# A change to a kernel

A Trainium2 kernel in Tile for eight cores. Each change is traced through the code before it is run; then its result is given, and at the end why.

## The reference

~~~python
import math
import jax, jax.numpy as jnp
from jax import lax
import numpy as np
D_MODEL = 2048
BATCH = 1
SEQ = 512
DEPTH = 1
EPS = 1e-6
MLA_HEADS = 8
QK_NOPE_DIM = 128
QK_ROPE_DIM = 64
V_HEAD_DIM = 128
QK_HEAD_DIM = QK_NOPE_DIM + QK_ROPE_DIM
Q_LORA_RANK = 512
KV_LORA_RANK = 512
MLA_WIDTH = MLA_HEADS * V_HEAD_DIM
CONV_GROUPS = 8
CONV_GROUP_DIM = 128
CONV_WIDTH = CONV_GROUPS * CONV_GROUP_DIM
MIX_WIDTH = MLA_WIDTH + CONV_WIDTH
CONV_KERNEL = 3
ROPE_THETA = 10000.0
Q_BLOCK = 128
IN_SPLITS = (Q_LORA_RANK, KV_LORA_RANK, QK_ROPE_DIM, CONV_WIDTH, CONV_WIDTH, CONV_WIDTH)
IN_WIDTH = sum(IN_SPLITS)
D_FF = 5632
kernel_name = "hymba_mla_shortconv_convffn_encoder_block"
def rmsnorm(x, g):
    xf = x.astype(jnp.float32)
    y = xf * lax.rsqrt(jnp.mean(xf * xf, axis=-1, keepdims=True) + EPS)
    return (y * g.astype(jnp.float32)).astype(x.dtype)
def conv3_centred(h, w):
    hp = jnp.pad(h, ((0, 0), (1, 1), (0, 0)))
    return hp[:, :-2] * w[0] + hp[:, 1:-1] * w[1] + hp[:, 2:] * w[2]
def rope_tables(seq, dim, dtype):
    pos = jnp.arange(seq, dtype=jnp.float32)
    inv_freq = 1.0 / (ROPE_THETA ** (jnp.arange(0, dim, 2, dtype=jnp.float32) / dim))
    ang = pos[:, None] * inv_freq[None, :]
    return jnp.cos(ang).astype(dtype), jnp.sin(ang).astype(dtype)
def apply_rope(x, cos, sin):
    half = x.shape[-1] // 2
    x1, x2 = x[..., :half], x[..., half:]
    c = cos[None, :, None, :]
    s = sin[None, :, None, :]
    return jnp.concatenate([x1 * c - x2 * s, x1 * s + x2 * c], axis=-1)
def dense_bidirectional_attention(q, k, v):
    b, s, h, dqk = q.shape
    dv = v.shape[-1]
    nb = s // Q_BLOCK
    scale = 1.0 / math.sqrt(dqk)
    qb = q.reshape(b, nb, Q_BLOCK, h, dqk).transpose(1, 0, 2, 3, 4)
    def one_block(q_blk):
        scores = jnp.einsum('bqhd,bkhd->bhqk', q_blk, k).astype(jnp.float32) * scale
        probs = jax.nn.softmax(scores, axis=-1).astype(v.dtype)
        return jnp.einsum('bhqk,bkhd->bqhd', probs, v)
    out = lax.map(one_block, qb)
    return out.transpose(1, 0, 2, 3, 4).reshape(b, s, h, dv)
def setup_float32(seed: int = 0) -> dict:
    key = jax.random.key(0)
    ks = jax.random.split(key, 20)
    f32 = jnp.float32
    def w(k, shape, fan_in):
        return jax.random.normal(k, shape, f32) * (fan_in ** -0.5)
    def gain(k, shape):
        return 1.0 + 0.02 * jax.random.normal(k, shape, f32)
    L = DEPTH
    return {
        "x": jax.random.normal(ks[0], (BATCH, SEQ, D_MODEL), f32),
        "attn_norm_g": gain(ks[1], (L, D_MODEL)),
        "w_in": w(ks[2], (L, D_MODEL, IN_WIDTH), D_MODEL),
        "q_a_norm_g": gain(ks[3], (L, Q_LORA_RANK)),
        "kv_a_norm_g": gain(ks[4], (L, KV_LORA_RANK)),
        "w_q_b": w(ks[5], (L, Q_LORA_RANK, MLA_HEADS * QK_HEAD_DIM), Q_LORA_RANK),
        "w_kv_b": w(ks[6], (L, KV_LORA_RANK, MLA_HEADS * (QK_NOPE_DIM + V_HEAD_DIM)), KV_LORA_RANK),
        "sc_conv_w": w(ks[7], (L, CONV_KERNEL, CONV_WIDTH), CONV_KERNEL),
        "out_norm_attn_g": gain(ks[8], (L, MLA_WIDTH)),
        "out_norm_conv_g": gain(ks[9], (L, CONV_WIDTH)),
        "w_o": w(ks[10], (L, MIX_WIDTH, D_MODEL), MIX_WIDTH),
        "ffn_norm_g": gain(ks[11], (L, D_MODEL)),
        "w_ffn_up": w(ks[12], (L, D_MODEL, 2 * D_FF), D_MODEL),
        "ffn_conv_w": w(ks[13], (L, CONV_KERNEL, 2 * D_FF), CONV_KERNEL),
        "ffn_conv_b": 0.01 * jax.random.normal(ks[14], (L, 2 * D_FF), f32),
        "w_ffn_down": w(ks[15], (L, D_FF, D_MODEL), D_FF),
        "final_norm_g": gain(ks[16], (D_MODEL,)),
    }
def reference_float32(x, attn_norm_g, w_in, q_a_norm_g, kv_a_norm_g, w_q_b, w_kv_b,
              sc_conv_w, out_norm_attn_g, out_norm_conv_g, w_o, ffn_norm_g,
              w_ffn_up, ffn_conv_w, ffn_conv_b, w_ffn_down, final_norm_g):
    b, s, _ = x.shape
    cos, sin = rope_tables(s, QK_ROPE_DIM, x.dtype)
    split_points = list(np.cumsum(IN_SPLITS)[:-1])
    for l in range(DEPTH):
        h = rmsnorm(x, attn_norm_g[l])
        z = h @ w_in[l]
        c_q, c_kv, k_rope, gate_b, gate_c, sc_h = jnp.split(z, split_points, axis=-1)
        q = (rmsnorm(c_q, q_a_norm_g[l]) @ w_q_b[l]).reshape(b, s, MLA_HEADS, QK_HEAD_DIM)
        q = jnp.concatenate([q[..., :QK_NOPE_DIM], apply_rope(q[..., QK_NOPE_DIM:], cos, sin)], axis=-1)
        kv = (rmsnorm(c_kv, kv_a_norm_g[l]) @ w_kv_b[l]).reshape(b, s, MLA_HEADS, QK_NOPE_DIM + V_HEAD_DIM)
        k_nope, v = kv[..., :QK_NOPE_DIM], kv[..., QK_NOPE_DIM:]
        k_pe = apply_rope(k_rope[:, :, None, :], cos, sin)
        k = jnp.concatenate([k_nope, jnp.broadcast_to(k_pe, (b, s, MLA_HEADS, QK_ROPE_DIM))], axis=-1)
        attn = dense_bidirectional_attention(q, k, v).reshape(b, s, MLA_WIDTH)
        y_conv = gate_b * conv3_centred(gate_c * sc_h, sc_conv_w[l])
        merged = jnp.concatenate([rmsnorm(attn, out_norm_attn_g[l]),
                                  rmsnorm(y_conv, out_norm_conv_g[l])], axis=-1)
        x = x + merged @ w_o[l]
        h = rmsnorm(x, ffn_norm_g[l])
        u = conv3_centred(h @ w_ffn_up[l], ffn_conv_w[l]) + ffn_conv_b[l]
        g, val = u[..., :D_FF], u[..., D_FF:]
        x = x + (jax.nn.silu(g) * val) @ w_ffn_down[l]
    return rmsnorm(x, final_norm_g)
_first_inputs = setup_float32
def setup_float32(seed=0):
    import zlib
    import numpy as np
    out = dict(_first_inputs(seed))
    spreads = {}
    factors = {'q_a_norm_g': 5.785,
     'kv_a_norm_g': 3.702,
     'out_norm_attn_g': 5.523,
     'out_norm_conv_g': 5.283,
     'ffn_norm_g': 5.075,
     'ffn_conv_b': 8.0,
     'final_norm_g': 2.907}
    for name, (base, spread) in spreads.items():
        noise = np.random.default_rng([zlib.crc32(name.encode()), seed]).standard_normal(out[name].shape)
        drawn = base * np.exp(spread * noise) if base else spread * noise
        out[name] = __import__('jax').numpy.asarray(drawn.astype(out[name].dtype))
    for name, factor in factors.items():
        out[name] = (out[name] * factor).astype(out[name].dtype)
    return out
_narrow_inputs = setup_float32
def setup_float32(seed=0):
    out = dict(_narrow_inputs(seed))
    wider = {'out_norm_attn_g': 3.41, 'out_norm_conv_g': 3.41, 'ffn_conv_b': 3.01, 'final_norm_g': 3.26}
    for name, times in wider.items():
        mean = out[name].mean()
        out[name] = (mean + times * (out[name] - mean)).astype(out[name].dtype)
    return out
_drawn_inputs = setup_float32
def setup_float32(seed=0):
    import zlib
    import numpy as np
    out = dict(_drawn_inputs(seed))
    spreads = {}
    factors = {}
    for name, (base, spread) in spreads.items():
        noise = np.random.default_rng([zlib.crc32(name.encode()), seed]).standard_normal(out[name].shape)
        drawn = base * np.exp(spread * noise) if base else spread * noise
        out[name] = __import__('jax').numpy.asarray(drawn.astype(out[name].dtype))
    for name, factor in factors.items():
        out[name] = (out[name] * factor).astype(out[name].dtype)
    return out
def setup_inputs():
    return {k: jnp.asarray(v).astype(jnp.bfloat16) for k, v in setup_float32(0).items()}
def reference(**inputs):
    out = reference_float32(**{k: v.astype(jnp.float32) for k, v in inputs.items()})
    return jax.tree.map(lambda v: v.astype(jnp.bfloat16), out)
~~~

## The kernel

This version passes the check below. Parts that the changes do not touch are left out, as marked.

~~~python
import math
import ml_dtypes
import numpy as np
from concourse import bass, mybir
BF = mybir.dt.bfloat16
F32 = mybir.dt.float32
HF = mybir.dt.float16
ACTF = mybir.ActivationFunctionType
OP = mybir.AluOpType
AX = mybir.AxisListType
PE = mybir.EngineType.PE
SP = mybir.EngineType.SP
EPS = 1e-6
S8 = ("core_a", "core_b", "hbm")
GROUPS = [list(range(8))]
NT = 4
def input_shard_spec():
    return {
# ... lines 19 to 21 left out
        "sc_conv_w": (None, None, S8),
        "out_norm_attn_g": (None, S8),
        "out_norm_conv_g": (None, S8),
        "w_o": (None, None, S8),
        "ffn_norm_g": (None, S8),
# ... lines 27 to 29 left out
def _tables():
    pos = np.arange(512, dtype=np.float32)
    inv = (1.0 / (10000.0 ** (np.arange(0, 64, 2, dtype=np.float32) / 64))).astype(np.float32)
    ang = pos[None, :] * inv[:, None]
    cos, sin = np.cos(ang), np.sin(ang)
    rope = np.concatenate([cos, cos, -sin, sin], axis=0)
    eye = np.eye(128, dtype=np.float32)
# ... lines 37 to 41 left out
def kernel(tc, ins, outs):
    nc = tc.nc
    out = outs[0]
    V, A, G, T = nc.vector, nc.scalar, nc.gpsimd, nc.tensor
    x = ins["x"]
    w_in = ins["w_in"]
    def dep(later, earlier):
        tc.add_manual_dep(
            later.ins,
            earlier.ins.name,
            mybir.DependencyInfo(mybir.DependencyClass.Sync, mybir.DependencyReason.DATA),
            reason="load order",
        )
    from contextlib import ExitStack
    with ExitStack() as es:
        cp = es.enter_context(tc.sbuf_pool(name="cp", bufs=1))
        ps = es.enter_context(tc.psum_pool(name="ps", bufs=1))
        es.enter_context(tc.manual_schedule(engines={PE, SP, mybir.EngineType.Activation, mybir.EngineType.DVE, mybir.EngineType.Pool}))
        def acc(name, dt=F32, n=512):
            return ps.tile([128, n], dt, name=name, tag="acc", bufs=6)
        def small(name, shape, dt=F32):
            return ps.tile(shape, dt, name=name, tag="small", bufs=2)
        tabb = cp.tile([128, 256], BF, name="tabb")
        eye = tabb[:, 0:128]
        dup = tabb[:, 128:256]
        ropet = cp.tile([128, 512], HF, name="ropet")
# ... lines 68 to 75 stand in the diff
        vec = cp.tile([128, 7], F32, name="vec")
        lvec = cp.tile([128, 8], F32, name="lvec")
        uvec = cp.tile([128, 48], F32, name="uvec")
        wo = cp.tile([128, 16, 256], BF, name="wo")
        UC = (256, 448)
        ug = [cp.tile([128, 16, c], BF, name=f"ug{i}") for i, c in enumerate(UC)]
        uv = [cp.tile([128, 16, c], BF, name=f"uv{i}") for i, c in enumerate(UC)]
# ... lines 83 to 89 stand in the diff
        q1 = p1.__enter__()
        xT = [q1.tile([128, 8, 256], BF, name=f"xT{i}") for i in range(4)]
        rC = q1.tile([128, 8, 66], BF, name="rC")
        xra = q1.tile([64, 8, 256], BF, name="xra")
        xr = q1.tile([128, NT, 256], BF, name="xr")
        xo2 = q1.tile([64, 2048], BF, name="xo2")
        wg = [q1.tile([128, 16, 128], BF, name=f"wg{i}") for i in range(2)]
        wq = q1.tile([128, 4, 256], BF, name="wq")
        wkv = q1.tile([128, 4, 256], BF, name="wkv")
        payx = [q1.tile([128, 256], BF, name=f"payx{i}") for i in range(4)]
# ... lines 100 to 116 stand in the diff
        csq = q1.tile([128, 512], BF, name="csq", tag="csq")
        qa_ = q1
        xo = qa_.tile([128, 1024], BF, name="xo", tag="xo")
        wc = qa_.tile([128, 16, 128], BF, name="wc", tag="wc")
        wkr = qa_.tile([128, 16, 128], BF, name="wkr", tag="wkr")
        sqj = qa_.tile([128, 1024], BF, name="sqj", tag="sqj")
        tab_np, rope_np = _tables()
# ... lines 124 to 131 stand in the diff
            return w_in[0, k0 * 128:k1 * 128, bass.ds(spid * 128 + off, 128)].rearrange("(k p) c -> p k c", p=128)
# ... lines 133 to 142 stand in the diff
            nc.sync.dma_start(out=urow[3 * h:3 * h + 3, :], in_=cw[h, :, bass.ds(spid * 704, 704)])
        nc.sync.dma_start(out=urow[6:8, :], in_=cb[:, bass.ds(spid * 704, 704)])
        V.memset(onesb[:], 1.0)
# ... lines 146 to 158 stand in the diff
            coll.wait_inc(coll.sems[i], inc, acquire=[dst])
            return coll.last_trigger
        P2 = "R p f -> S p R f"
        def rsqrt(dst, src):
            G.tensor_tensor(dst, src, mhalf[0:src.shape[0], 0:src.shape[-1]], OP.pow)
        def bc(name, r, dst, pool):
            hl = pool.tile([128, 2 * NT], BF, name=f"hl_{name}")
            hilo(hl[:], r, NT)
            for t in range(NT):
                for s in range(2):
                    T.matmul(dst[:, t * 128:(t + 1) * 128], hl[:, s * NT + t:s * NT + t + 1].to_broadcast([128, 128]), eye,
                             start=(s == 0), stop=(s == 1))
        pg = small("pg", [128, 16], BF)
        T.transpose(pg[:], garow[:], eye[0:16, 0:16])
        V.tensor_copy(ga[:], pg[:])
        for i in range(4):
            pt = acc(f"pt{i}", BF, 256)
            for b in range(2):
# ... lines 177 to 197 stand in the diff
        warm(4)
        mse = q1.tile([128, 1], F32, name="mse")
        V.tensor_copy(mse[:], pss[:])
        rxo = q1.tile([128, 1], F32, name="rxo")
        rsqrt(rxo[:], mse[:])
        V.tensor_copy(payc[:, 64:65], rxo[:])
        V.tensor_copy(payc[:, 65:66], rxo[:])
        prx = small("prx", [128, 64])
        T.matmul(prx[:], payc[0:64, 64:65].to_broadcast([64, 128]), eye[0:64, 0:64], start=True, stop=True)
        lastx = V.tensor_copy(payc[:, 0:64], prx[:])
        bcast(c1, 0, rC, payc, P2)
        d = nc.sync.dma_start(out=wkv[:], in_=ins["w_kv_b"][0].rearrange("(k p) c -> p k c", p=128))
        dep(d, lastx)
        nc.sync.dma_start(out=ropet[:], in_=rope_d[:, :])
        rxb = rC[:, :, 0:64]
        pl = small("pl", [128, 8], BF)
        T.transpose(pl[:], lrow[:], eye[0:8, 0:8])
        V.tensor_copy(lvec[:], pl[:])
        G.tensor_copy(gcol[:], lvec[:, bass.ds(gpid, 1)])
        goa, goc, gf = vec[:, 0:1], vec[:, 1:2], vec[:, 2:4]
# ... lines 218 to 237 stand in the diff
            lastc = V.scalar_tensor_tensor(
                pay1[:, hs].rearrange("p (r t) -> p r t", r=4), pc[h][:].rearrange("p (r t) -> p r t", r=4), gcol[:],
                rxb[:, 4 * h:4 * h + 4, :], OP.mult, OP.mult)
            bcast(c1, (1, 15)[h], r1[:, :, hs], pay1[:, hs], P2)
            A.activation(csq[:, hs], pc[h][:], ACTF.Square)
        d = nc.sync.dma_start(out=wkr[:, :, 0:64], in_=w_in[0, :, 1024:1088].rearrange("(k p) c -> p k c", p=128))
        dep(d, lastc)
# ... lines 245 to 254 stand in the diff
        nc.sync.dma_start(out=xo2[:], in_=x[0, :, :])
        nc.sync.dma_start(out=wg[0][:, 0:8, :], in_=win(1088 + 1024, 0, 8))
        pv = small("pv", [128, 7], BF)
        T.transpose(pv[:], vrow[:], eye[0:7, 0:7])
        V.tensor_copy(vec[:], pv[:])
        pz = {}
        def conv_mm(i, n0=0, n1=16):
            if i not in pz:
                pz[i] = acc(f"pz{i}")
            for n in range(n0, n1):
                k = n
                T.matmul(pz[i][:], wg[i][:, k, :], xk(k), start=(n == 0), stop=(n == 15))
        qb = q1
        qn = qb.tile([128, 512], HF, name="qn", tag="qn")
        qa = qb.tile([128, 512], HF, name="qa")
        kn = qb.tile([128, 512], HF, name="kn")
        vv = qb.tile([128, NT, 128], BF, name="vv")
        ssq = qb.tile([128, 2, NT], F32, name="ssq")
        ssq8 = ssq[:].rearrange("p a b -> p (a b)")
        rqk = qb.tile([128, 2, NT], F32, name="rqk")
        rqs = qb.tile([128, NT], F32, name="rqs")
# ... lines 276 to 278 left out
        for h in range(2):
            hs = slice(256 * h, 256 * h + 256)
            for k in range(4):
                T.matmul(pkn[:, hs], wkv[:, k, 0:128], r1[:, 4 + k, hs], start=(k == 0), stop=(k == 3))
            for t in (2 * h, 2 * h + 1):
                for k in range(4):
                    T.matmul(pvv[:, t * 128:(t + 1) * 128], r1[:, 4 + k, t * 128:(t + 1) * 128], wkv[:, k, 128:256],
                             start=(k == 0), stop=(k == 3))
        G.tensor_copy(ropeo[:], ropet[:, bass.ds(gpid * 64, 64)])
        V.tensor_tensor(roperx[:], ropeo[:], payc[:, 0:64], OP.mult)
        def q_stat(i):
            sumr(ssq[:, i, :], rs[:, 4 * i:4 * i + 4, :], NT)
            rsqrt(rqk[:, i, :], ssq[:, i, :])
        q_stat(1)
        V.tensor_copy(wkr[:, :, 64:96], wkr[:, :, 32:64])
        V.tensor_copy(wkr[:, :, 96:128], wkr[:, :, 0:32])
# ... lines 295 to 301 stand in the diff
        kro = q1.tile([128, 64], HF, name="kro")
        V.tensor_tensor(kro[:], pk[:], roperx[:], OP.mult)
        pk2 = small("pk2", [128, 64])
        T.matmul(pk2[:], dup, kro[:], start=True, stop=True)
        lastk = V.tensor_copy(payk[:], pk2[:])
        bcast(c1, 3, rk, payk, P2)
        q_stat(0)
        rkvb = qb.tile([128, 512], F32, name="rkvb", tag="rkvb")
        A.copy(rkvb[:], prkv[:])
        pqn = acc("pqn")
        for k in range(4):
            T.matmul(pqn[:], wq[:, k, 0:128], r1[:, k, :], start=(k == 0), stop=(k == 3))
        A.copy(qn[:], pqn[:])
        V.tensor_copy(wq[:, :, 192:224], wq[:, :, 160:192])
        V.tensor_copy(wq[:, :, 224:256], wq[:, :, 128:160])
        V.tensor_tensor(kn[:], pkn[:], rkvb[:], OP.mult)
# ... lines 318 to 320 left out
        V.tensor_scalar(rqs[:], rqk[:, 0, :], 1.0 / math.sqrt(192.0), None, OP.mult)
        for h in range(2):
            hs = slice(256 * h, 256 * h + 256)
            V.tensor_tensor(qa[:, hs], pqa[:, hs], rope[:, hs], OP.mult)
        for t in range(NT):
            A.activation(vv[:, t, :], pvv[:, t * 128:(t + 1) * 128], ACTF.Copy, scale=rkv[:, t:t + 1])
        G.tensor_tensor(rx2[:].rearrange("p (r t) -> p r t", r=8), rxb, rxb, OP.mult)
        inc = c1.remote_dma_broadcast_einops(xra[:], xo2[:], remote_sem=c1.sems[12], rearrange="R p (S c) -> S p R c")
        c1.wait_inc(c1.sems[12], inc, acquire=[xra[:]])
        w_up = ins["w_ffn_up"]
        def wup(base, c0, n):
            return w_up[0, :, bass.ds(spid * 704 + base + c0, n)].rearrange("(k p) c -> p k c", p=128)
        d = nc.sync.dma_start(out=wg[0][:, 8:16, :], in_=win(1088 + 1024, 8, 16))
        dep(d, lastk)
        nc.sync.dma_start(out=wg[1][:], in_=win(1088 + 2048))
        wg.append(q1.tile([128, 16, 128], BF, name="wg2", tag="wc"))
        nc.sync.dma_start(out=wg[2][:], in_=win(1088))
        nc.sync.dma_start(out=wo[:], in_=ins["w_o"][0].rearrange("(k p) c -> p k c", p=128))
        nc.sync.dma_start(out=ug[0][:], in_=wup(0, 0, 256))
        mx = qb.tile([128, NT], F32, name="mx")
        nb = qb.tile([128, NT], F32, name="nb")
        sm = qb.tile([128, NT], F32, name="sm")
        ri = qb.tile([128, NT], F32, name="ri")
        pr = [qb.tile([128, 512], BF, name=f"pr{t}") for t in range(NT)]
        pT = qb.tile([128, NT, 512], BF, name="pT", tag="wkr")
        def soft_a(t):
            ss = acc(f"ss{t}")
            c = slice(t * 128, (t + 1) * 128)
            T.matmul(ss[:], qn[:, c], kn[:], start=True, stop=False)
            T.matmul(ss[:], qa[:, c], rk[:].rearrange("p r c -> p (r c)"), start=False, stop=True)
            V.tensor_reduce(mx[:, t:t + 1], ss[:], AX.X, OP.max)
            V.scalar_tensor_tensor(nb[:, t:t + 1], mx[:, t:t + 1], -1.0, rqs[:, t:t + 1], OP.mult, OP.mult)
            A.activation(pr[t][:], ss[:], ACTF.Exp, bias=nb[:, t:t + 1], scale=rqs[:, t:t + 1],
                         accum_out=sm[:, t:t + 1])
        def soft_b(t):
            V.reciprocal(ri[:, t:t + 1], sm[:, t:t + 1])
            V.tensor_scalar(pr[t][:], pr[t][:], ri[:, t:t + 1], None, OP.mult)
# ... lines 358 to 366 left out
        zs0 = qb.tile([128, 512], F32, name="zs0", tag="rkvb")
        tp = qb.tile([128, 514], BF, name="tp")
        cu = qb.tile([128, 512], F32, name="cu")
        osq = qb.tile([128, 512], BF, name="osq")
        def pv_t(t):
            pp = acc("pp", BF, 512)
            for k in range(NT):
                T.transpose(pp[:, k * 128:(k + 1) * 128], pr[t][:, k * 128:(k + 1) * 128], eye)
            A.copy(pT[:, :, t * 128:(t + 1) * 128], pp[:].rearrange("p (k c) -> p k c", k=NT))
        def pv_a(h):
            po = acc("po", F32, 256)
            hs = slice(h * 256, (h + 1) * 256)
            for k in range(NT):
                T.matmul(po[:], vv[:, k, :], pT[:, k, hs], start=(k == 0), stop=(k == NT - 1))
            A.activation(osq[:, hs], po[:], ACTF.Square, scale=1024 ** -0.5)
            V.tensor_scalar(payo[h][:, 0:256], po[:], goa, None, OP.mult)
        def pv_b(h):
            pos = small("pos", [128, 2])
# ... lines 385 to 391 stand in the diff
        V.tensor_tensor(zs0[:], pz[0][:], rx2[:], OP.mult)
        pv_t(0)
        pv_t(1)
        conv_mm(1, 0, 4)
        pv_a(0)
        pv_t(2)
        pv_t(3)
        conv_mm(1, 4, 8)
        lasto = pv_b(0)
        pv_a(1)
        conv_mm(1, 8, 12)
        pv_b(1)
        conv_mm(1, 12, 16)
        V.memset(tp[:, 0:1], 0.0)
        V.memset(tp[:, 513:514], 0.0)
        V.tensor_tensor(tp[:, 1:513], pz[1][:], zs0[:], OP.mult)
        for h in range(2):
            c0 = 256 * h
            A.mul(cu[:, c0:c0 + 256], tp[:, 1 + c0:257 + c0], scw[:, 1:2])
        def conv_cu(h):
            c0 = 256 * h
# ... lines 413 to 420 stand in the diff
            for n in range(n0, n1):
                k = n
                T.matmul(pz2[h][:], wg[2][:, k, :], xk(k)[:, 4 * h:4 * h + 4, :], start=(n == 0), stop=(n == 15))
        gate_b(0)
        for hh in range(2):
            G.tensor_copy(xr[64 * hh:64 * hh + 64, :, :], xra[:, hh:8:2, :])
        yv = qb.tile([128, 512], BF, name="yv", tag="csq")
        ysq = qb.tile([128, 512], BF, name="ysq", tag="qn")
        def y_a(h):
            hs = slice(h * 256, (h + 1) * 256)
            V.tensor_tensor(yv[:, hs], pz2[h][:], cu[:, hs], OP.mult)
            A.activation(ysq[:, hs], yv[:, hs], ACTF.Square, scale=1024 ** -0.5)
            V.tensor_scalar(payy[h][:, 0:256], yv[:, hs], goc, None, OP.mult)
        def y_b(h):
            pys = small("pys", [128, 2])
# ... lines 436 to 460 stand in the diff
            for k in range(8):
                T.matmul(pat[t][:], ro[h][:, k, j * 128:(j + 1) * 128], wo[:, k, :], start=(k == 0), stop=(k == 7))
        def attn_ev(t):
            V.scalar_tensor_tensor(xc[:, t, :], pat[t][:], ra[:, t:t + 1], xr[:, t, :], OP.mult, OP.add)
        def conv_mm2(t):
            h, j = divmod(t, 2)
            pcv[t] = acc(f"pcv{t}", F32, 256)
            for k in range(8):
# ... lines 469 to 475 stand in the diff
        p2 = {}
        def x2_tr(t):
            p2[t] = acc(f"p2{t}", BF, 256)
# ... lines 479 to 487 stand in the diff
        def x2_fp(t):
            V.scalar_tensor_tensor(x2[:, t, :], pcv[t][:], rc[:, t:t + 1], xc[:, t, :], OP.mult, OP.add)
        w_dn = ins["w_ffn_down"]
        def load_wd(j):
            return nc.sync.dma_start(
                out=wd[:, j, :, :],
# ... lines 494 to 506 stand in the diff
        T.transpose(pu[:, 40:48], urow[:, 576:704], eye[0:8, 0:8])
        V.tensor_copy(uvec[:], pu[:])
        pm = small("pm", [64, 8], BF)
        T.transpose(pm[:], urow[:, 640:704], eye[0:8, 0:8])
        um = cp.tile([128, 4], F32, name="um")
        V.tensor_copy(um[0:64, 0:3], pm[:, 0:3])
# ... lines 513 to 535 stand in the diff
        conv_mm2(2)
        conv_ev2(2)
        conv_mm2(3)
        x2_tr(2)
        conv_ev2(3)
        last2 = x2_send(2)
        x2_fp(2)
        x2_fp(3)
        r2 = cp.tile([128, NT], F32, name="r2")
        r2hl = cp.tile([128, 8], BF, name="r2hl")
        pr2 = acc("pr2")
# ... lines 547 to 553 stand in the diff
            for j in range(2):
                t = 2 * h + j
                for s in range(2):
                    c = 4 * h + 2 * s + j
                    T.matmul(pr2[:, t * 128:(t + 1) * 128], r2hl[:, c:c + 1].to_broadcast([128, 128]), eye,
                             start=(s == 0), stop=(s == 1))
            A.copy(r2b[:, h * 256:(h + 1) * 256], pr2[:, h * 256:(h + 1) * 256])
        pus = {}
        def up_mm(j, gate, halves=(0, 1), ks=range(16)):
            if (j, gate) not in pus:
                pus[(j, gate)] = acc(f"pu{j}{int(gate)}")
            pu_ = pus[(j, gate)]
            if j < 5:
                w = (ug if gate else uv)[0 if j < 2 else 1]
                c0 = (j if j < 2 else j - 2) * 128
            else:
                w, c0 = wmix, 0
            for h in halves:
                for k in ks:
                    T.matmul(pu_[:, h * 256:(h + 1) * 256], w[:, k, c0:c0 + 128], r3[h][:, k // 2, :, (k % 2) * 128:(k % 2) * 128 + 128],
# ... lines 574 to 576 left out
        x2_tr(3)
        last3 = x2_send(3)
        up_mm(0, True, (0,), range(8, 16))
        d = nc.sync.dma_start(out=uv[0][:], in_=wup(5632, 0, 256))
        dep(d, last3)
        nc.sync.dma_start(out=ug[1][:], in_=wup(0, 256, 448))
        nc.sync.dma_start(out=uv[1][:], in_=wup(5632, 256, 448))
        for j in range(5):
            load_wd(j)
        for half in range(2):
            nc.sync.dma_start(
                out=wdh[64 * half:64 * half + 64, :, :],
                in_=w_dn[0].rearrange("(m h q) c -> h q m c", h=2, q=704)[half, 640:704])
        nc.sync.dma_start(out=gfin[:], in_=ins["final_norm_g"][:].unsqueeze(0).to_broadcast([128, 256]))
        r2_stat(0)
        r2_stat(1)
        cc.close()
        p1.__exit__(None, None, None)
# ... lines 595 to 606 stand in the diff
            V.memset(prs[i][:, 513:514], 0.0)
        cnt = [0]
        wmix = q2.tile([128, 16, 128], BF, name="wmix")
        def up_ew(pu_, w0, w1, w2, bb, name):
            p = prs[cnt[0] % 3]
            cnt[0] += 1
            u = q2.tile([128, 512], F32, name=f"u_{name}", tag="u", bufs=4)
            V.tensor_tensor(p[:, 1:513], pu_[:], r2b[:], OP.mult)
            A.activation(u[:], p[:, 1:513], ACTF.Identity, scale=w1, bias=bb)
            V.scalar_tensor_tensor(u[:], p[:, 0:512], w0, u[:], OP.mult, OP.add)
            V.scalar_tensor_tensor(u[:], p[:, 2:514], w2, u[:], OP.mult, OP.add)
            return u
        def silu(dst, src):
            A.activation(dst, src, ACTF.Silu)
# ... lines 621 to 623 left out
        def gate_ew(j):
            u = up_ew(pus[(j, True)], *taps(j, 0), f"g{j}")
            s = q2.tile([128, 512], BF, name=f"sg{j}", tag="sg", bufs=3)
            silu(s[:], u[:])
            sg[j] = s
        def val_ew(j):
            u = up_ew(pus[(j, False)], *taps(j, 1), f"v{j}")
            V.tensor_tensor(av[j][:], u[:], sg[j][:], OP.mult)
            bcast(c2, j, ar[j], av[j], P2)
# ... lines 633 to 646 left out
            gate_ew(j)
        for j in (2, 3):
            up_mm(j, False)
            val_ew(j)
        up_mm(5, True)
        u = up_ew(pus[(5, True)], um[:, 0:1], um[:, 1:2], um[:, 2:3], um[:, 3:4], "m")
        s = q2.tile([128, 512], BF, name="sg5", tag="sg", bufs=3)
        silu(s[64:128, :], u[0:64, :])
        V.tensor_tensor(av[5][64:128, :], u[64:128, :], s[64:128, :], OP.mult)
        inc = c2.remote_dma_broadcast_einops(ar[5][64:128], av[5][64:128], remote_sem=c2.sems[5], repeat=P2)
        c2.wait_inc(c2.sems[5], inc, acquire=[ar[5][64:128]])
        up_mm(4, True)
        gate_ew(4)
# ... lines 660 to 667 stand in the diff
            t, c0, n = parts[i]
            ts = slice(t * 128, t * 128 + 128)
            nr = 8 if j < 5 else 4
            for r in range(nr):
                if j < 5:
                    lhs, rhs = ar[j][:, r, ts], wd[:, j, r, c0:c0 + n]
                else:
                    lhs, rhs = ar[5][:, 2 * r + 1, ts], wdh[:, r, c0:c0 + n]
                T.matmul(pd[i][:], lhs, rhs, start=i not in started, stop=last and r == nr - 1, skip_group_check=True)
                started.add(i)
# ... lines 678 to 711 stand in the diff
        for i in range(LAST + 2):
# ... lines 713 to 720 stand in the diff
~~~

## The check

Each version is built for the chip and then run in the instruction-level simulator with its race detector on. The run must end, and the outputs must be finite and agree with the reference within bounds. A version can fail by a data race, a semaphore race, a deadlock, NaN or inf, wrong values, a read of memory that it has not written, or a refusal by the build. The simulator fills memory that was never written with NaN and refuses most reads of bytes that still belong to an earlier tile. Tile gives a tile its slot at its first write; tiles of one tag take their slots in the order in which the code first writes them, while other ready work may be reordered; a deadlock over slots is found when the kernel is built.

## Change 1, to the kernel above

~~~diff
--- before.py
+++ after.py
@@ -68,8 +68,7 @@
         rope = ropet[:]
         onesb = cp.tile([128, 128], BF, name="onesb")
         mhalf = cp.tile([128, 8], F32, name="mhalf")
-        garow = cp.tile([16, 128], BF, name="garow")
-        vrow = cp.tile([7, 128], BF, name="vrow")
+        garow = cp.tile([16, 128], BF, name="garow", tag="garow")
         lrow = cp.tile([8, 128], BF, name="lrow")
         urow = cp.tile([8, 704], BF, name="urow")
         ga = cp.tile([128, 16], F32, name="ga")
@@ -83,7 +82,7 @@
         wd = cp.tile([128, 5, 8, 256], BF, name="wd")
         wdh = cp.tile([128, 4, 256], BF, name="wdh")
         gfin = cp.tile([128, 256], BF, name="gfin")
-        r3 = [cp.tile([128, 8, 2, 258], BF, name=f"r3{h}") for h in range(2)]
+        r3 = [cp.tile([128, 8, 2, 260], BF, name=f"r3{h}") for h in range(2)]
         x2 = cp.tile([128, NT, 256], F32, name="x2")
         r2b = cp.tile([128, 512], F32, name="r2b")
         p1 = tc.sbuf_pool(name="p1", bufs=1)
@@ -100,17 +99,18 @@
         payc = q1.tile([128, 66], BF, name="payc")
         pay1 = q1.tile([128, 512], HF, name="pay1")
         r1 = q1.tile([128, 8, 512], HF, name="r1")
-        pays = q1.tile([128, 8], BF, name="pays")
-        rs = q1.tile([128, 8, 8], BF, name="rs")
+        pays = q1.tile([128, 16], BF, name="pays")
+        rs = q1.tile([128, 8, 16], BF, name="rs")
         payk = q1.tile([128, 64], HF, name="payk")
         rk = q1.tile([128, 8, 64], HF, name="rk")
-        payy = [q1.tile([128, 260], BF, name=f"payy{h}") for h in range(2)]
-        ry = [q1.tile([128, 8, 260], BF, name=f"ry{h}") for h in range(2)]
-        payo = [q1.tile([128, 260], BF, name=f"payo{h}") for h in range(2)]
-        ro = [q1.tile([128, 8, 260], BF, name=f"ro{h}") for h in range(2)]
-        pay3 = [q1.tile([128, 258], BF, name=f"pay3{t}") for t in range(NT)]
+        payy = [q1.tile([128, 264], BF, name=f"payy{h}") for h in range(2)]
+        ry = [q1.tile([128, 8, 264], BF, name=f"ry{h}") for h in range(2)]
+        payo = [q1.tile([128, 264], BF, name=f"payo{h}") for h in range(2)]
+        ro = [q1.tile([128, 8, 264], BF, name=f"ro{h}") for h in range(2)]
+        pay3 = [q1.tile([128, 260], BF, name=f"pay3{t}") for t in range(NT)]
         rx2 = q1.tile([128, 512], F32, name="rx2")
         rx4 = q1.tile([128, NT], F32, name="rx4")
+        rx4s = q1.tile([128, NT], F32, name="rx4s")
         gcol = q1.tile([128, 1], F32, name="gcol")
         ropeo = q1.tile([128, 64], F32, name="ropeo")
         roperx = q1.tile([128, 64], F32, name="roperx")
@@ -124,8 +124,8 @@
         tab_d = nc.inline_tensor(tab_np, name="tabs")
         rope_d = nc.inline_tensor(rope_np, name="ropes")
         spid = nc.sync.partition_id()
+        A.dma_start(out=xo[:], in_=x[0].rearrange("t (h c) -> h t c", h=2))
         A.dma_start(out=tabb[:], in_=tab_d[:, :])
-        A.dma_start(out=xo[:], in_=x[0].rearrange("t (h c) -> h t c", h=2))
         A.dma_start(out=garow[:], in_=ins["attn_norm_g"][0].rearrange("(k p) -> k p", p=128))
         gpid = nc.gpsimd.partition_id()
         def win(off, k0=0, k1=16):
@@ -133,10 +133,6 @@
         nc.sync.dma_start(out=wc[:], in_=win(0))
         A.dma_start(out=lrow[0:4, :], in_=ins["q_a_norm_g"][0].rearrange("(k p) -> k p", p=128))
         A.dma_start(out=lrow[4:8, :], in_=ins["kv_a_norm_g"][0].rearrange("(k p) -> k p", p=128))
-        nc.sync.dma_start(out=vrow[0:1, :], in_=ins["out_norm_attn_g"][:, :])
-        nc.sync.dma_start(out=vrow[1:2, :], in_=ins["out_norm_conv_g"][:, :])
-        nc.sync.dma_start(out=vrow[2:4, :], in_=ins["ffn_norm_g"][0].rearrange("(k p) -> k p", p=128))
-        nc.sync.dma_start(out=vrow[4:7, :], in_=ins["sc_conv_w"][0])
         cw = ins["ffn_conv_w"][0].rearrange("t (h c) -> h t c", h=2)
         cb = ins["ffn_conv_b"][0].rearrange("(h c) -> h c", h=2)
         for h in range(2):
@@ -146,13 +142,20 @@
         V.memset(mhalf[:], -0.5)
         shared = xT + [rC, r1, rs, rk, ry[0], ry[1], ro[0], ro[1], r3[0], r3[1], xra]
         cc = es.enter_context(ExitStack())
-        c1 = cc.enter_context(tc.collective(replica_groups=GROUPS, shared_outs=[b[:] for b in shared], sems=18))
-        def hilo(dst, src, n, parts=0):
-            eps = EPS / parts if parts else 0.0
+        c1 = cc.enter_context(tc.collective(replica_groups=GROUPS, shared_outs=[b[:] for b in shared], sems=19))
+        def hilo(dst, src, n, eps=0.0):
             V.tensor_scalar(dst[:, 0:n], src, eps, None, OP.add)
             return V.scalar_tensor_tensor(dst[:, n:2 * n], src, eps, dst[:, 0:n], OP.add, OP.subtract)
+        def words(pay, c0, n, senders):
+            w = pay[:, c0:c0 + 4 * n].bitcast(F32)
+            V.memset(w[:, n:2 * n], EPS / senders)
+            return w[:, 0:n]
+        wy = [words(payy[h], 256, 2, 8) for h in range(2)]
+        wo_ = [words(payo[h], 256, 2, 8) for h in range(2)]
+        ws = words(pays, 0, 4, 4)
+        w3 = [words(pay3[t], 256, 1, 8) for t in range(NT)]
         def sumr(dst, rcv, n):
-            V.tensor_reduce(dst, rcv.rearrange("p r (s t) -> p t r s", s=2), AX.XY, OP.add)
+            V.tensor_reduce(dst, rcv.bitcast(F32).rearrange("p r (s t) -> p t r s", s=2), AX.XY, OP.add)
         def bcast(coll, i, dst, src, pat):
             dst, src = dst[:], src[:]
             inc = coll.remote_dma_broadcast_einops(dst, src, remote_sem=coll.sems[i], repeat=pat)
@@ -177,21 +180,31 @@
                 kk = i * 2 + b
                 T.transpose(pt[:, b * 128:(b + 1) * 128], xo[:, kk * 128:(kk + 1) * 128], eye)
             V.tensor_tensor(
-                payx[i][:].rearrange("p (h b t) -> p b h t", h=2, b=2),
+                payx[i][:].rearrange("p (b h t) -> p b h t", h=2, b=2),
                 pt[:].rearrange("p (b h t) -> p b h t", b=2, h=2),
                 ga[:].rearrange("p (h b) -> p b h", h=2)[:, i * 2:i * 2 + 2, :].unsqueeze(3).to_broadcast([128, 2, 2, 64]),
                 OP.mult,
             )
-            bcast(c1, (10, 11, 13, 14)[i], xT[i], payx[i], P2)
+            if i < 3:
+                bcast(c1, (10, 11, 13)[i], xT[i], payx[i], P2)
+            else:
+                for b in range(2):
+                    bs = slice(b * 128, b * 128 + 128)
+                    bcast(c1, (14, 18)[b], xT[i][:, :, bs], payx[i][:, bs], P2)
         def warm(n):
             pw = small("pw", [128, 256])
             for i in range(n):
                 T.matmul(pw[:], eye, tabb[:], start=True, stop=True, skip_group_check=True)
+        vrow = cp.tile([7, 128], BF, name="vrow", tag="garow")
+        nc.sync.dma_start(out=vrow[0:1, :], in_=ins["out_norm_attn_g"][:, :])
+        nc.sync.dma_start(out=vrow[1:2, :], in_=ins["out_norm_conv_g"][:, :])
+        nc.sync.dma_start(out=vrow[2:4, :], in_=ins["ffn_norm_g"][0].rearrange("(k p) -> k p", p=128))
+        nc.sync.dma_start(out=vrow[4:7, :], in_=ins["sc_conv_w"][0])
         warm(10)
         ssx = q1.tile([128, 1], F32, name="ssx")
         A.activation(sqj[:], xo[:], ACTF.Square, scale=2048 ** -0.5, accum_out=ssx[:])
         sxh = q1.tile([128, 2], BF, name="sxh")
-        hilo(sxh[:], ssx[:], 1, 2)
+        hilo(sxh[:], ssx[:], 1, EPS / 2)
         pss = small("pss", [128, 1])
         for s in range(2):
             T.matmul(pss[:], dup, sxh[:, s:s + 1], start=(s == 0), stop=(s == 1))
@@ -218,20 +231,21 @@
         scw = vec[:, 4:7]
         def xk(k):
             h, b = divmod(k, 8)
-            c0 = (h * 2 + b % 2) * 64
+            c0 = (b % 2 * 2 + h) * 64
             return xT[b // 2][:, :, c0:c0 + 64]
-        KORD = [0, 1, 8, 9, 2, 3, 10, 11, 4, 5, 12, 13, 6, 7, 14, 15]
+        KORD = [0, 1, 8, 9, 2, 3, 10, 11, 4, 5, 12, 13, 6, 14, 7, 15]
         for hh in range(2):
             V.tensor_copy(rx4[64 * hh:64 * hh + 64, :], rC[64 * hh:64 * hh + 64, hh:8:2, 64])
+        V.tensor_tensor(rx4s[:], rx4[:], rx4[:], OP.mult)
         pc = [acc(f"pc{h}", F32, 256) for h in range(2)]
         def c_mm(n, h):
             k = KORD[n]
             T.matmul(pc[h][:], wc[:, k, :], xk(k)[:, 4 * h:4 * h + 4, :], start=(n == 0), stop=(n == 15))
-        for n in range(12):
+        for n in range(14):
             for h in range(2):
                 c_mm(n, h)
         for h in range(2):
-            for n in range(12, 16):
+            for n in range(14, 16):
                 c_mm(n, h)
         for h in range(2):
             hs = slice(256 * h, 256 * h + 256)
@@ -245,10 +259,7 @@
         pcs = small("pcs", [128, NT])
         for t in range(NT):
             T.matmul(pcs[:, t:t + 1], csq[:, t * 128:(t + 1) * 128], onesb[:, 0:1], start=True, stop=True)
-        scs = q1.tile([128, NT], F32, name="scs")
-        V.scalar_tensor_tensor(scs[:], pcs[:], 1.0 / 512, rx4[:], OP.mult, OP.mult)
-        V.tensor_tensor(scs[:], scs[:], rx4[:], OP.mult)
-        lasts = hilo(pays[:], scs[:], NT, 4)
+        lasts = V.scalar_tensor_tensor(ws, pcs[:], 1.0 / 512, rx4s[:], OP.mult, OP.mult)
         bcast(c1, 2, rs, pays, P2)
         d = nc.sync.dma_start(out=wq[:, :, 0:192], in_=ins["w_q_b"][0].rearrange("(k p) c -> p k c", p=128))
         dep(d, lasts)
@@ -295,7 +306,7 @@
         pk = small("pk", [128, 64])
         for k in range(16):
             h, b = divmod(k, 8)
-            c0 = (h * 2 + b % 2) * 64
+            c0 = (b % 2 * 2 + h) * 64
             T.matmul(pk[:], wkr[:, k, :], payx[b // 2][:, c0:c0 + 64], start=(k == 0), stop=(k == 15))
         prkv = acc("prkv")
         bc("rkv", rkv, prkv, qb)
@@ -385,7 +396,7 @@
             for j in range(2):
                 t = 2 * h + j
                 T.matmul(pos[:, j:j + 1], osq[:, t * 128:(t + 1) * 128], onesb[:, 0:1], start=True, stop=True)
-            last = hilo(payo[h][:, 256:260], pos[:], 2, 8)
+            last = V.tensor_copy(wo_[h], pos[:])
             bcast(c1, 4 + h, ro[h], payo[h], P2)
             return last
         conv_mm(0, 3, 16)
@@ -413,8 +424,6 @@
             cuh = cu[:, c0:c0 + 256]
             V.scalar_tensor_tensor(cuh, tp[:, c0:c0 + 256], scw[:, 0:1], cuh, OP.mult, OP.add)
             V.scalar_tensor_tensor(cuh, tp[:, 2 + c0:258 + c0], scw[:, 2:3], cuh, OP.mult, OP.add)
-            cu3 = cuh.rearrange("p (r t) -> p r t", r=4)
-            V.tensor_tensor(cu3, cu3, rxb[:, 4 * h:4 * h + 4, :], OP.mult)
         conv_cu(0)
         pz2 = [acc(f"pz2{h}", F32, 256) for h in range(2)]
         def gate_b(h, n0=0, n1=16):
@@ -436,25 +445,24 @@
             for j in range(2):
                 t = 2 * h + j
                 T.matmul(pys[:, j:j + 1], ysq[:, t * 128:(t + 1) * 128], onesb[:, 0:1], start=True, stop=True)
-            last = hilo(payy[h][:, 256:260], pys[:], 2, 8)
+            last = V.tensor_tensor(wy[h], pys[:], rx4s[:, 2 * h:2 * h + 2], OP.mult)
             bcast(c1, 6 + h, ry[h], payy[h], P2)
             return last
         ra = qb.tile([128, NT], F32, name="ra")
         rc = qb.tile([128, NT], F32, name="rc")
         def stat(dst, sums_ap, tag):
-            nn = sums_ap.shape[2] // 2
+            nn = sums_ap.shape[2] // 4
             tmp = qb.tile([128, nn], F32, name=f"st_{tag}")
             sumr(tmp[:], sums_ap, nn)
             rsqrt(dst, tmp[:])
         xc = qb.tile([128, NT, 256], F32, name="xc")
         x2h = qb.tile([128, NT, 256], BF, name="x2h", tag="sqj")
-        ss2 = qb.tile([128, NT], F32, name="ss2")
-        sj2 = qb.tile([128, 256], BF, name="sj2")
         pat, pcv = {}, {}
         def attn_stat(h):
-            stat(ra[:, 2 * h:2 * h + 2], ro[h][:, :, 256:260], f"ra{h}")
+            stat(ra[:, 2 * h:2 * h + 2], ro[h][:, :, 256:264], f"ra{h}")
         def conv_stat(h):
-            stat(rc[:, 2 * h:2 * h + 2], ry[h][:, :, 256:260], f"rc{h}")
+            stat(rc[:, 2 * h:2 * h + 2], ry[h][:, :, 256:264], f"rc{h}")
+            V.tensor_tensor(rc[:, 2 * h:2 * h + 2], rc[:, 2 * h:2 * h + 2], rx4[:, 2 * h:2 * h + 2], OP.mult)
         def attn_mm(t):
             h, j = divmod(t, 2)
             pat[t] = acc(f"pat{t}", F32, 256)
@@ -469,7 +477,7 @@
                 T.matmul(pcv[t][:], ry[h][:, k, j * 128:(j + 1) * 128], wo[:, 8 + k, :], start=(k == 0), stop=(k == 7))
         def conv_ev2(t):
             V.scalar_tensor_tensor(x2h[:, t, :], pcv[t][:], rc[:, t:t + 1], xc[:, t, :], OP.mult, OP.add)
-            A.activation(sj2[:], x2h[:, t, :], ACTF.Square, scale=2048 ** -0.5, accum_out=ss2[:, t:t + 1])
+            return A.activation(yv[:, 0:256], x2h[:, t, :], ACTF.Square, scale=2048 ** -0.5, accum_out=w3[t])
         def conv_wo(t):
             conv_mm2(t)
             conv_ev2(t)
@@ -479,9 +487,8 @@
             for f in range(2):
                 T.transpose(p2[t][:, f * 128:f * 128 + 128], x2h[:, t, f * 128:(f + 1) * 128], eye)
         def x2_send(t):
-            V.tensor_tensor(pay3[t][:, 0:256].rearrange("p (f c) -> p f c", f=2), p2[t][:].rearrange("p (f c) -> p f c", f=2),
+            last = V.tensor_tensor(pay3[t][:, 0:256].rearrange("p (f c) -> p f c", f=2), p2[t][:].rearrange("p (f c) -> p f c", f=2),
                             gf.unsqueeze(2).to_broadcast([128, 2, 128]), OP.mult)
-            last = hilo(pay3[t][:, 256:258], ss2[:, t:t + 1], 1, 8)
             h, j = divmod(t, 2)
             bcast(c1, (8, 9, 16, 17)[t], r3[h][:, :, j, :], pay3[t], P2)
             return last
@@ -494,13 +501,29 @@
                 in_=w_dn[0].rearrange("(r q) c -> q r c", q=704)[j * 128:(j + 1) * 128])
         y_a(0)
         conv_cu(1)
-        gate_b(1, 0, 10)
+        gate_b(1)
         y_b(0)
-        gate_b(1, 10, 16)
         y_a(1)
         attn_stat(0)
         attn_mm(0)
         y_b(1)
+        attn_stat(1)
+        attn_mm(1)
+        attn_ev(0)
+        attn_ev(1)
+        conv_mm2(0)
+        conv_stat(0)
+        conv_ev2(0)
+        conv_mm2(1)
+        x2_tr(0)
+        conv_ev2(1)
+        x2_send(0)
+        attn_mm(2)
+        x2_tr(1)
+        x2_send(1)
+        conv_stat(1)
+        x2_fp(0)
+        x2_fp(1)
         pu = small("pu", [128, 48], BF)
         for j in range(5):
             T.transpose(pu[:, 8 * j:8 * j + 8], urow[:, j * 128:(j + 1) * 128], eye[0:8, 0:8])
@@ -513,23 +536,6 @@
         V.tensor_copy(um[0:64, 3:4], pm[:, 6:7])
         V.tensor_copy(um[64:128, 0:3], uvec[64:128, 43:46])
         V.tensor_copy(um[64:128, 3:4], uvec[64:128, 47:48])
-        attn_stat(1)
-        attn_mm(1)
-        attn_ev(0)
-        attn_ev(1)
-        conv_mm2(0)
-        conv_stat(0)
-        conv_ev2(0)
-        conv_mm2(1)
-        x2_tr(0)
-        conv_ev2(1)
-        x2_send(0)
-        x2_fp(0)
-        attn_mm(2)
-        x2_tr(1)
-        conv_stat(1)
-        x2_send(1)
-        x2_fp(1)
         attn_ev(2)
         attn_mm(3)
         attn_ev(3)
@@ -547,7 +553,7 @@
         def r2_stat(h):
             h2 = slice(2 * h, 2 * h + 2)
             tmp = cp.tile([128, 2], F32, name=f"st_r2{h}")
-            V.tensor_reduce(tmp[:], r3[h][:, :, :, 256:258].rearrange("p r j s -> p j r s"), AX.XY, OP.add)
+            V.tensor_reduce(tmp[:], r3[h][:, :, :, 256:260].bitcast(F32).rearrange("p r j s -> p j r s"), AX.XY, OP.add)
             rsqrt(r2[:, h2], tmp[:])
             hilo(r2hl[:, 4 * h:4 * h + 4], r2[:, h2], 2)
         def r2_bc(h):
@@ -595,12 +601,16 @@
         q2 = es.enter_context(tc.sbuf_pool(name="p2", bufs=1, reuse_waits="tile"))
         ar = [q2.tile([128, 8, 512], BF, name=f"ar{j}") for j in range(6)]
         r4 = [q2.tile([128, 8, 260], BF, name=f"r4{t}") for t in range(NT - 1)]
-        r4 += [q2.tile([128, 8, 128], BF, name="r43"), q2.tile([128, 8, 132], BF, name="r44")]
+        r4 += [q2.tile([128, 8, 192], BF, name="r43"), q2.tile([128, 8, 70], BF, name="r44")]
         av = [q2.tile([128, 512], BF, name=f"av{j}") for j in range(6)]
         pay4 = [q2.tile([128, 260], BF, name=f"pay4{t}") for t in range(NT - 1)]
-        pay4 += [q2.tile([128, 128], BF, name="pay43"), q2.tile([128, 132], BF, name="pay44")]
-        c2 = es.enter_context(tc.collective(
-            replica_groups=GROUPS, shared_outs=[b[:] for b in ar + r4], sems=11))
+        pay4 += [q2.tile([128, 192], BF, name="pay43"), q2.tile([128, 70], BF, name="pay44")]
+        w4 = [words(pay4[t], 256, 1, 8) for t in range(NT - 1)]
+        w44 = pay4[4][:, 64:70].bitcast(F32)
+        V.memset(w44[:, 2:3], EPS / 8)
+        w4 += [w44[:, 0:1], w44[:, 1:2]]
+        cc2 = es.enter_context(ExitStack())
+        c2 = cc2.enter_context(tc.collective(replica_groups=GROUPS, shared_outs=[b[:] for b in ar], sems=6))
         prs = [q2.tile([128, 514], BF, name=f"prs{i}") for i in range(3)]
         for i in range(3):
             V.memset(prs[i][:, 0:1], 0.0)
@@ -660,8 +670,10 @@
         up_mm(4, False)
         val_ew(4)
         G.tensor_copy(ar[5][0:64, 1:8:2, :], ar[5][64:128, 0:8:2, :])
+        cc2.close()
+        c3 = es.enter_context(tc.collective(replica_groups=GROUPS, shared_outs=[b[:] for b in r4], sems=5))
         LAST = NT - 1
-        parts = [(t, 0, 256) for t in range(LAST)] + [(LAST, 0, 128), (LAST, 128, 128)]
+        parts = [(t, 0, 256) for t in range(LAST)] + [(LAST, 0, 192), (LAST, 192, 64)]
         pd = [acc(f"pd{i}", F32, n) for i, (_, _, n) in enumerate(parts)]
         started = set()
         def dn_j(i, j, last=False):
@@ -678,34 +690,32 @@
         def finish(t):
             st = q2.tile([128, 1], F32, name=f"fs{t}")
             if t < LAST:
-                sumr(st[:], r4[t][:, :, 256:258], 1)
+                sumr(st[:], r4[t][:, :, 256:260], 1)
             else:
-                V.tensor_reduce(st[:], r4[4][:, :, 128:132], AX.XY, OP.add)
+                V.tensor_reduce(st[:], r4[4][:, :, 64:70].bitcast(F32), AX.XY, OP.add)
             rf = q2.tile([128, 1], F32, name=f"rf{t}")
             rsqrt(rf[:], st[:])
             ot = q2.tile([128, 8, 256], BF, name=f"ot{t}", tag="ot", bufs=2)
             if t < LAST:
                 V.tensor_scalar(ot[:], r4[t][:, :, 0:256], rf[:], None, OP.mult)
             else:
-                A.mul(ot[:, 0:4, 0:128], r4[3][:, 0:4, :], rf[:])
-                V.tensor_scalar(ot[:, 4:8, 0:128], r4[3][:, 4:8, :], rf[:], None, OP.mult)
-                V.tensor_scalar(ot[:, :, 128:256], r4[4][:, :, 0:128], rf[:], None, OP.mult)
-            nc.sync.dma_start(out=out[0, t * 128:(t + 1) * 128, :], in_=ot[:].rearrange("p r c -> p (r c)"))
-        s34 = q2.tile([128, 2], F32, name="s34")
+                A.mul(ot[:, :, 192:256], r4[4][:, :, 0:64], rf[:])
+                V.tensor_scalar(ot[:, :, 0:192], r4[3][:], rf[:], None, OP.mult)
+            return ot
+        def store(t, ot):
+            return nc.sync.dma_start(out=out[0, t * 128:(t + 1) * 128, :], in_=ot[:].rearrange("p r c -> p (r c)"))
         def tail(i):
             t, c0, n = parts[i]
             x3 = q2.tile([128, 256], F32, name=f"x3{i}", tag="x3", bufs=2)
             V.tensor_tensor(x3[:, 0:n], pd[i][:], x2[:, t, c0:c0 + n], OP.add)
             s3 = q2.tile([128, 256], BF, name=f"s3{i}", tag="s3", bufs=2)
-            s4 = q2.tile([128, 1], F32, name=f"s4{i}")[:] if i < LAST else s34[:, i - LAST:i - LAST + 1]
-            A.activation(s3[:, 0:n], x3[:, 0:n], ACTF.Square, scale=2048 ** -0.5, accum_out=s4)
-            V.tensor_tensor(pay4[i][:, 0:n], x3[:, 0:n], gfin[:, c0:c0 + n], OP.mult)
-            if i < LAST:
-                hilo(pay4[i][:, n:n + 2], s4, 1, 8)
-                V.memset(pay4[i][:, n + 2:n + 4], 0.0)
-            elif i > LAST:
-                hilo(pay4[i][:, n:n + 4], s34[:], 2, 16)
-            bcast(c2, 6 + i, r4[i], pay4[i], P2)
+            if i <= LAST:
+                A.activation(s3[:, 0:n], x3[:, 0:n], ACTF.Square, scale=2048 ** -0.5, accum_out=w4[i])
+            else:
+                V.scalar_tensor_tensor(s3[:, 0:n], x3[:, 0:n], 1.0 / 2048, x3[:, 0:n], OP.mult, OP.mult, accum_out=w4[i])
+            last = V.tensor_tensor(pay4[i][:, 0:n], x3[:, 0:n], gfin[:, c0:c0 + n], OP.mult)
+            bcast(c3, i, r4[i], pay4[i], P2)
+            return last
         for j in (0, 1):
             for i in range(LAST):
                 dn_j(i, j)
@@ -713,8 +723,10 @@
             for j in (0, 1, 2, 3, 5, 4):
                 if j > 1 or i >= LAST:
                     dn_j(i, j, j == 4)
-            tail(i)
+            lastp = tail(i)
             if 0 < i < LAST:
-                finish(i - 1)
-        finish(LAST - 1)
-        finish(LAST)
+                store(i - 1, finish(i - 1))
+            elif i == LAST:
+                held = finish(LAST - 1)
+        dep(store(LAST - 1, held), lastp)
+        store(LAST, finish(LAST))
~~~

### Trace

**Step 1, hunks in order.**
- `garow` and `vrow` share tag "garow" in `cp`. `r3` rows go from 258 to 260.
- `pays` and `rs` are 16 wide, `payy`/`ry`/`payo`/`ro` 264, `pay3` 260. `rx4s` is new.
- The `xo` load precedes `tabb`. The `vrow` loads move later on SP.
- `c1` has 19 semaphores. `hilo` takes `eps`. `words` and the float32 views `wy`, `wo_`, `ws`, `w3` are new. `sumr` bitcasts.
- `payx` becomes (b h t), and `xT[3]` is sent as two halves on 14 and 18. `xk`, `KORD` and the `pk` loop follow.
- `scs` goes. The rx factor moves from `conv_cu` to `y_b` and `conv_stat`.
- `conv_ev2` uses `yv` as scratch and accumulates into `w3`. The `x2` sequence is reordered.
- `r4`/`pay4` split 192+64. `c2` closes early and `c3` opens for `r4`. The tail and the stores are reordered.

**Step 2, tag "garow".** Could `vrow` overwrite `garow` early, or wait for ever? `garow` is first written by `A.dma_start(out=garow[:]...)` and its only printed reader is `T.transpose(pg[:], garow[:], eye[0:16, 0:16])`, earlier in the code than the first `vrow` DMA. That transpose needs `tabb` and `garow`, both on the A queue, and nothing from later SP loads. SP already holds `wc` and the `urow` loads in front. `vrow` is first read at `T.transpose(pv[:], vrow[:], ...)`, after its four loads cover rows 0:1, 1:2, 2:4, 4:7. There is no cycle, and every row is written.

**Step 3, xT layout.** Does any reader keep the old column order? The write is now `payx[i][:].rearrange("p (b h t) -> p b h t", ...)`: b at 128·b, h at 64·h. `xk` gives `c0 = (b % 2 * 2 + h) * 64`. For k=0, c0=0; k=9 (h=1, b=1), c0=192; k=15 (h=1, b=7), tile 3, c0=192. The `pk` loop has the same formula. `xT[3]` half 0 holds k=6 and 14, half 1 k=7 and 15; `KORD` ends 6, 14, 7, 15, a permutation of 0..15, and the loops split at 14. Each half's wait acquires its own destination slice. `wc[:, k, :]` uses the same k, so products pair correctly.

**Step 4, semaphore indices of c1.** Used: 0, 1, 15, 2, 3, 4, 5, 6, 7, 8, 9, 16, 17, 10, 11, 13, 14, 18, 12. That is 0 to 18, each once, matching `sems=19`. No wait can be met by another broadcast's increments.

**Step 5, float32 words in payloads.** Is every byte sent written, and do the counts agree?
- `ws`: `pays[:, 0:16]` is 8 words, 4..7 memset to EPS/4, 0..3 written by the `scalar_tensor_tensor` on `pcs`. `sumr` on `rs[:, 4*i:4*i+4, :]` sums 4 senders: EPS.
- `payy`/`payo`: columns 256:264 are 4 words, two memset to EPS/8, two written in `y_b`/`pv_b`. `nn = 8 // 4 = 2`, eight senders.
- `pay3`: 256:260, word 1 memset, word 0 from `accum_out=w3[t]`. `r2_stat` reduces over r and s of [128, 8, 2, 2] viewed p j r s.

Alignment: offsets are 0 or 512 bytes, row pitches 32, 528 and 520 bytes, all multiples of 4. The Trainium skill's SBUF page asks for a start at a multiple of the element size, which holds. The low halves of float32 words may look like bf16 NaN patterns, but the broadcast has bf16 on both sides and so does not convert. The arithmetic reads are through `bitcast(F32)`.

**Step 6, hilo callers.** `hilo(sxh[:], ssx[:], 1, EPS / 2)` equals the old `parts=2`. `bc` and `r2_stat` pass no eps, giving 0. No printed caller still passes a sender count.

**Step 7, the moved rx factor.** Does y keep its value? `conv_cu` no longer multiplies by `rxb`, so `yv` lacks one rx per token. The mean square gets `rx4s[:, 2*h:2*h+2]`, and `conv_stat` multiplies the rsqrt by `rx4`. The result is yv·rx / sqrt(mean(yv²)·rx²+EPS), as in the reference. `rx4[64*hh+p, t]` takes `rC[..., 2t+hh, 64]`, the token t·128+64hh+p, matching the partitions of `pys` and `pcv`. `rx4s` is computed long before its reads. Each instruction has at most one PSUM input (`pcs`, `pys`). `zs0` still carries rx² through `rx2`.

**Step 8, yv as scratch.** `A.activation(yv[:, 0:256], x2h...)` follows both `y_a` calls. The readers of `yv[:, 0:256]` are the Square on A and `V.tensor_scalar(payy[0]...)`; Tile tracks the write-after-read on the tile. No later read of `yv` is printed.

**Step 9, PSUM slots after the reorder.** "acc" has 6. Order: pz20, pz21, pat0, pat1, pcv0, pcv1, p20, pat2, p21, pat3, pcv2, pcv3. p20 needs pz20, freed by `y_a(0)`; pat2 needs pz21, freed by `y_a(1)`; p21 and pat3 need pat0 and pat1, freed by `attn_ev(0)` and `attn_ev(1)`. pcv2 and pcv3 can take p20's slot after `x2_send(0)` and p21's after `x2_send(1)`. On V, `x2_fp(0)` follows `conv_stat(1)`, which needs `ry[1]` from all cores; `y_b(1)` is earlier on every core. V's `uvec` copy and `um` copies wait for PE transposes preceding `attn_mm(3)`. "small": pys0, pys1, pu, pm, where pu needs `y_b(0)` done and pm needs `y_b(1)` done, both earlier. No loop appears.

**Step 10, the tail words.** `pay4[4][:, 64:70]` is 3 words at byte 128. Word 2 is memset EPS/8, word 0 is `w4[3]`, word 1 `w4[4]`. `tail(3)` writes word 0 from A into `pay4[4]`, sent only in `tail(4)`. `finish(3)` reduces 8×3 words: both partial sums plus EPS. `r4[4]` pitch is 140 bytes, divisible by 4. Widths 192 and 64 agree in `parts`, `pay4`, `r4` and the two `ot` writes, which cover 0:256.

**Step 11, the new V accumulator.** `V.scalar_tensor_tensor(s3, x3, 1.0/2048, x3, mult, mult, accum_out=w4[i])`: all in SBUF, the accumulator float32. Would it read unwritten `w4[4]`, or combine by op1 instead of summing? The Trainium skill's VectorE page describes the accumulator form as a main instruction plus an accumulator read with no inputs, so the old bytes are not an operand. Which operation it folds with is not stated for this instruction. This remains the least supported line.

**Step 12, c2 closed, c3 opened.** `c2` uses 0..5 with `sems=6`; `c3` uses 0..4 with `sems=5`. All six `ar` broadcasts carry their `wait_inc` before `cc2.close()`. Later `dn_j` reads of `ar` depend on the acquire, as `up_mm` reads of `r3` after `cc.close()` do. `r4` is touched only through `c3`. What the close puts on the queues is not shown.

**Step 13, store order.** "ot" has 2 slots: ot2 needs store(0), ot3 needs store(1), both issued inside the loop. `finish(2)` at i=3 needs `tail(2)` of all cores, earlier on each. `dep(store(2, held), lastp)` waits on V's multiply in `tail(4)`, which does not need ot2 stored. No deadlock arises.

**Step 14, space.** `vrow`, `sj2`, `ss2` and `scs` leave; `r3`, `ry`, `ro` and `rs` add a few hundred bytes. In p2 the 1024 gained by `r4[3]` is nearly offset by 992 lost in `r4[4]`. Growth is negligible.

**Step 15, forecast.** No fault is established. The riskiest new access is the `accum_out=w4[i]` write in `tail(4)`, covered only by the accumulator description; next is the float32 data in bf16 payloads, closed by `bitcast(F32)` in `sumr`. If the version fails, wrong values from that accumulator or a refusal of it are likeliest. A pass is expected.

Verdict before the run: it passes the check (chance of passing: 76 in 100).

### Result

The version produced NaN or inf.

~~~text
concourse.bass_interp.WorkerFailure: Worker process crashed during simulation: 1 (exit code 1), 3 (exit code 1), 4 (exit code 1), 5 (exit code 1), 6 (exit code 1), 7 (exit code 1), 8 (exit code 1)
Worker 1 raised bass_rust.NonfiniteError: pays_147 has 2 nan elements, 0.09765625%
(The other workers' errors are in this exception's `raised`, and on stderr.)
~~~

## Trying a fix

Step 5 names this exposure and wrongly clears it: it admits low halves shaped like bf16 NaN, but argues only from the missing conversion. Two of the 2048 bf16 elements of `pays` [128, 16] are NaN patterns, exactly 0.09765625%, so the whole payload was read as bf16. `bcast(c1, 2, rs, pays, P2)` does that.

The `words` views of `payy`, `payo`, `pay3` and `pay4` travel by the same `bcast`. The transfer has to name 4-byte elements on both sides. A float32 view suits the mixed payloads as well: its exponent lies in the upper half, and a finite bf16 or float16 there never gives an all-ones float32 exponent. So the line inside `bcast` mends every printed place at once, with the bytes unchanged.

~~~diff
--- before.py
+++ after.py
@@ -158,5 +158,5 @@
             V.tensor_reduce(dst, rcv.bitcast(F32).rearrange("p r (s t) -> p t r s", s=2), AX.XY, OP.add)
         def bcast(coll, i, dst, src, pat):
-            dst, src = dst[:], src[:]
+            dst, src = dst[:].bitcast(F32), src[:].bitcast(F32)
             inc = coll.remote_dma_broadcast_einops(dst, src, remote_sem=coll.sems[i], repeat=pat)
             coll.wait_inc(coll.sems[i], inc, acquire=[dst])
~~~

Every payload `bcast` sends has an even last extent, even outer steps and a 4-byte start: 66, 16, 64, 264, 260, 192, 70 and the 128- and 256-column slices. Both sides change dtype together, and finite data remains finite in the view. No space or semaphore count moves. The new risk is a collective that refuses a bitcast view of a shared tile; behind it, the accumulator in `tail(4)` is still unrun. A pass is likelier than not. Chance of passing: 77 in 100.

The patched version passed the check.

The run confirms the view: with `.bitcast(F32)` on both sides the version passes, and it was not run on a chip. The same bytes move in the same order, so the patch only quiets the check; it gives up no overlap and no part of the change. The forecast's "Every payload `bcast` sends" omits the 512-column `av[j]` of `val_ew`, also even in extent. That the other payloads needed the view was not tested singly. Step 5 also argued from the `bitcast(F32)` of the arithmetic reads, and not only from the missing conversion; that argument does not cover the send either.

## Why change 1 failed

The rule is that values must be finite in the dtype under which most instructions read them, a send by `bcast` included. It comes from the message together with the repair, since the patched version differs only in the dtype under which `bcast` reads and writes. Before the change `hilo` wrote real bf16 pairs, so the old dtype of the send suited what the payloads held.

On a chip this push would copy the bytes unaltered and `sumr` would read them as float32, so only the checker objects (not run).

The trace in hindsight. Step 5 stood at the spot: "The low halves of float32 words may look like bf16 NaN patterns, but the broadcast has bf16 on both sides and so does not convert." That is true of the copied bytes, but the step assumed that a copy's values are not tested. The check names "NaN or inf" as a failure of its own beside "wrong values", and does not confine it to the outputs. Together with `dst, src = dst[:], src[:]` on a tile declared `BF`, and 512 float32 results whose lower halves nothing constrains, this pointed to failure at such a send. Counting those words against one bf16 exponent pattern in 256 would have shown that a hit was to be expected.

Step 15 closed the same risk with `bitcast(F32)` in `sumr`, which governs the receiver's arithmetic and not the send. Its other suspect, the `accum_out=w4[i]` of `V.scalar_tensor_tensor` from step 11, still stands in the patched version, which passed.

To carry over. When a float32 value is packed into a bf16 tile, check the dtype under which every later instruction reads it, sends included: the simulator tests most reads for finite values in that dtype, even where only bytes are moved.
